# A change to a kernel

A Trainium2 kernel in Tile. Each change is traced through the code before it is run; then its result is given, and at the end why.

## The inputs

From the reference program:

~~~python
D_MODEL = 1024
BATCH = 1
SEQ = 512
DEPTH = 1
MEM_LEN = 256
POOL_WINDOWS = (2, 4, 8, 16)
POOL_GROUPS = 4
POOL_GROUP_DIM = D_MODEL // 8
POOL_DIM = POOL_GROUPS * POOL_GROUP_DIM
MLA_HEADS = 8
QK_NOPE_DIM = 128
QK_ROPE_DIM = 64
V_HEAD_DIM = 128
Q_LORA_RANK = 384
KV_LORA_RANK = 256
MLA_V_DIM = MLA_HEADS * V_HEAD_DIM
ROPE_THETA = 10000.0
Q_BLOCK = 128
XATTN_HEADS = 4
XATTN_HEAD_DIM = 128
XATTN_DIM = XATTN_HEADS * XATTN_HEAD_DIM
N_BRANCHES = 3
IN_SPLIT_SIZES = (POOL_DIM, Q_LORA_RANK, KV_LORA_RANK, QK_ROPE_DIM, XATTN_DIM, N_BRANCHES * D_MODEL)
D_IN = sum(IN_SPLIT_SIZES)
N_GROUPS = 4
EXPERTS_PER_GROUP = 8
N_EXPERTS = N_GROUPS * EXPERTS_PER_GROUP
TOP_K = 2
D_EXPERT = D_MODEL // 4
MOE_BLOCK = 128
RMS_EPS = 1e-6
NEG_INF = -1e30
kernel_name = "hybrid_pool_mla_memxattn_hmoe"
~~~

The reference program's inputs, by name, type and shape:

~~~text
x: float32 [1, 512, 1024]
mem: float32 [1, 256, 1024]
positions: int32 [1, 512]
mix_norm_g: float32 [1, 1024]
w_in: float32 [1, 1024, 4800]
gate_b: float32 [1, 3, 1024]
q_norm_g: float32 [1, 384]
w_uq: float32 [1, 384, 1536]
kv_norm_g: float32 [1, 256]
w_uk: float32 [1, 256, 1024]
w_uv: float32 [1, 256, 1024]
pool_w: float32 [1, 4, 128, 128]
pool_scale: float32 [1, 512]
mem_norm_g: float32 [1, 1024]
w_mem_kv: float32 [1, 1024, 1024]
w_br_pool: float32 [1, 512, 1024]
w_br_mla: float32 [1, 1024, 1024]
w_br_mem: float32 [1, 512, 1024]
w_out: float32 [1, 1024, 1024]
ffn_norm_g: float32 [1, 1024]
w_router_group: float32 [1, 1024, 4]
b_router_group: float32 [1, 4]
w_router_expert: float32 [1, 1024, 32]
b_router_expert: float32 [1, 32]
w_gate_e: float32 [1, 32, 1024, 256]
w_up_e: float32 [1, 32, 1024, 256]
w_down_e: float32 [1, 32, 256, 1024]
final_norm_g: float32 [1024]
~~~

## The kernel

This version passes the check below. Parts that the changes do not touch are left out, as marked.

~~~python
from contextlib import ExitStack
import numpy as np
import concourse.bass as bass
import concourse.tile as tile
from concourse import mybir
from concourse._compat import with_exitstack
F32 = mybir.dt.float32
F32R = mybir.dt.float32r
BF16 = mybir.dt.bfloat16
I32 = mybir.dt.int32
AF = mybir.ActivationFunctionType
OP = mybir.AluOpType
AX = mybir.AxisListType.X
PSUM = bass.MemoryType.PSUM
DRAM = bass.MemoryType.DRAM
T = 512
D = 1024
MEM = 256
KD = 8
HEADS = 8
XHEADS = 4
WINDOWS = (2, 4, 8, 16)
NG = 4
EPG = 8
NE = 32
DE = 256
CAP = 64
EPS = 1e-6
NEG = -1e30
C_IDENT, C_ONES, C_IOTA1, C_TOKS, C_IO4, C_IO32 = 0, 128, 256, 320, 448, 452
C_TOKID, C_TILE, C_INVF, C_SGN, C_CNT, C_END = 484, 488, 492, 493, 494, 558
B_IDENT, B_ONES, B_MASK, B_TRI = 0, 128, 256, 384
P_MIX, P_MEM, P_Q, P_KV, P_PS, P_GB, P_FFN, P_END = 0, 8, 16, 19, 21, 25, 49, 57
@with_exitstack
def trunk_and_moe(ctx, tc, a, out):
    nc = tc.nc
    v, s, g, pe = nc.vector, nc.scalar, nc.gpsimd, nc.tensor
    def pool(name, **kw):
        return tc.tile_pool(name=name, bufs=1, reuse_waits="tile", **kw)
    opened = []
    class Scope:
        def __init__(self, name, **kw):
            self.cm = pool(name, **kw)
            self.p = self.cm.__enter__()
            opened.append(self)
        def close(self):
            self.cm.__exit__(None, None, None)
            opened.remove(self)
    cst = Scope("cst").p
# ... lines 50 to 53 left out
    UA = UAs.p
    ACs = Scope("ac")
    AC = ACs.p
    UBs = Scope("ub")
    UB = UBs.p
# ... lines 59 to 62 left out
    PA = PAs.p
    n = [0]
    def nm(b):
        n[0] += 1
        return f"{b}{n[0]}"
    def at(dt=F32, shape=(128, 512)):
        return UA.tile(list(shape), dt, tag="u", name=nm("u"), bufs=8)
    def bt(dt=F32, shape=(128, 512)):
        return UB.tile(list(shape), dt, tag="u", name=nm("u"), bufs=5)
    def wt(tag, dt=F32R):
        return G2.tile([128, 1024], dt, tag=tag, name=nm(tag), bufs=3)
    def box():
        c = [W0.tile([128, 2, T], F32R, tag="e0", name=nm("box"), bufs=6) for _ in range(6)]
        return [x[:, i] for x in c for i in range(2)]
    def act(dt=F32):
        return AC.tile([128, 512], dt, tag="a", name=nm("a"), bufs=8)
    def gt(dt=F32, shape=(128, 512)):
        return G1.tile(list(shape), dt, tag="g", name=nm("g"), bufs=36)
    def mt(dt=F32, shape=(128, 512)):
        return G2.tile(list(shape), dt, tag="m", name=nm("m"), bufs=6)
    def rt(dt=F32, shape=(128, 1024)):
        return UA.tile(list(shape), dt, tag="r", name=nm("r"), bufs=3)
    def bank(p, tag, bufs, shape=(128, 512)):
        return p.tile(list(shape), F32, tag=tag, name=nm(tag), bufs=bufs)
    def mmb():
        return bank(PA, "mm", 4)
    K = cst.tile([128, C_END], F32, name="K")
    PR = cst.tile([128, P_END], F32, name="PR")
    KB = cst.tile([128, 512], BF16, name="KB")
    ident = K[:, C_IDENT:C_IDENT + 128]
    ones = K[:, C_ONES:C_ONES + 128]
    eps = cst.tile([128, 1], F32, name="eps")
    wr = cst.tile([128, KD, 36], F32, name="wr")
    brb = cst.tile([128, 36], F32, name="brb")
    sync = nc.sync
    def sub_lo(lo, x, hi, eng):
        eng.tensor_tensor(lo, x, hi.bitcast(F32), op=OP.subtract)
    def split(hi, lo, x, eng=None, scale=None):
        if scale is None:
            s.copy(hi, x)
            sub_lo(lo, x, hi, eng or v)
        else:
            s.activation(hi, x, AF.Copy, scale=scale)
            v.scalar_tensor_tensor(lo, x, scale, hi.bitcast(F32), op0=OP.mult, op1=OP.subtract)
    def rsqrt(dst, ms, inv):
        s.activation(dst, ms, AF.Sqrt, bias=eps[:, 0:1], scale=inv)
        v.reciprocal(dst, dst)
    GORDER = [(1, d) for d in range(KD)] + [(2, 0)] + [(0, d) for d in range(KD)] + [(2, d) for d in range(1, KD)]
# ... lines 111 to 126 left out
    LD = 3
    class Stream:
        raw, done, at = {}, {}, 0
        nload = nsplit = 0
        def cuts(self, c, cols):
            return (slice(0, 256), slice(256, cols)) if c == 0 else (slice(0, cols),)
        def load(self, upto):
            while self.nload < min(upto, len(chunks)):
                name, i, cols = chunks[self.nload]
                r = rt()
                for cs in self.cuts(self.nload, cols):
                    sync.dma_start(r[:, cs], a[name][i][:, cs])
                self.raw[self.nload] = r
                self.nload += 1
        def split(self, upto):
            while self.nsplit < min(upto, len(chunks)):
                c = self.nsplit
                self.load(c + 1)
                cols = chunks[c][2]
                r = self.raw.pop(c)
                hi, lo = wt("wh"), wt("wl")
                name = chunks[c][0]
                on_v = name == "w_o" or c < 2
                for cs in self.cuts(c, cols):
                    s.copy(hi[:, cs], r[:, cs])
                    sub_lo(lo[:, cs], r[:, cs], hi[:, cs], v if on_v else g)
                self.done[c] = (hi, lo)
                self.nsplit += 1
        def use(self, name, i, ahead=2):
            c = self.at
            assert chunks[c][:2] == (name, i), (chunks[c], name, i)
            self.at += 1
            self.split(c + 1 + ahead)
            self.load(self.nsplit + LD)
            return self.done.pop(c)
    WS = Stream()
    def mm3(ps, terms, start=True, stop=True):
        m = len(terms)
        for i, (lh, ll, rh, rl) in enumerate(terms):
            pe.matmul(ps, lhsT=lh, rhs=rh, start=start and i == 0, stop=False)
            pe.matmul(ps, lhsT=lh, rhs=rl, start=False, stop=False)
        for i, (lh, ll, rh, rl) in enumerate(terms):
            pe.matmul(ps, lhsT=ll, rhs=rh, start=False, stop=stop and i == m - 1)
    def kterms(w, rhs, n=KD, base=0):
        return [(w[0][:, (base + k) * 128:(base + k + 1) * 128], w[1][:, (base + k) * 128:(base + k + 1) * 128], rhs[k][0], rhs[k][1])
                for k in range(n)]
    late = []
    def defer(n, f):
        late.append([n, f])
    def tick():
        for e in late:
            e[0] -= 1
        for e in [e for e in late if e[0] <= 0]:
            late.remove(e)
            e[1]()
    order = tc.manual_schedule()
    order.__enter__()
    sync.dma_start(PR, a["params"])
    g.memset(eps, EPS)
    s.activation(brb[:, 0:1], eps, AF.Sqrt)
    wz = gt(BF16, (128, 512))
    v.memset(wz, 0.0)
    ps = mmb()
# ... lines 190 to 195 left out
    for k in range(KD):
        xrs.append(mt() if k < 6 else gt())
        sync.dma_start(xrs[k], a["xT"][:, k])
        if k == 0:
            WS.load(1)
        def square():
            sq, x = sqo.pop(0)
            s.activation(sq, x, AF.Square)
        xr = xrs[k]
        h, l = (xbox[2 * k], xbox[2 * k + 1]) if k < 6 else (bt(F32R), bt(F32R))
        gk = PR[:, P_MIX + k:P_MIX + k + 1]
        split(h, l, xr, scale=gk)
        if k == 0:
            WS.split(1)
        xs.append((h, l))
        sq = gt()
        if k % 2:
            sqo.append((sq, xr))
        else:
            g.tensor_tensor(sq, xr, xr, op=OP.mult)
        sqs.append(sq)
    WS.load(2)
    for sq in sqs[2::2]:
        g.tensor_tensor(sqs[0], sqs[0], sq, op=OP.add)
    WS.split(2)
    while sqo:
        square()
    sync.dma_start(K, a["consts"])
    acc = sqs[1]
    for sq in sqs[3::2] + sqs[:1]:
        v.tensor_tensor(acc, acc, sq, op=OP.add)
    rx = gt()
    def unit(name, i, rhs):
        w = WS.use(name, i)
        ps = mmb()
        mm3(ps, kterms(w, rhs))
        tick()
        return ps
    def inproj(c):
        return unit("w_in", c, xs)
    def scaled(ps, alloc, eng=None):
        z = alloc()
        v.tensor_tensor(z, ps, rx, op=OP.mult)
        return z
    def squared(z):
        q = gt()
        s.activation(q, z, AF.Square)
        return q
    def latent_norm(sq):
        ps = mmb()
        for i, q in enumerate(sq):
            pe.matmul(ps, lhsT=ones, rhs=q, start=i == 0, stop=i == len(sq) - 1)
        r = gt()
        rsqrt(r, ps, 1.0 / (128 * len(sq)))
        return r
    def latent_end(z, r, gcol, res):
        v.scalar_tensor_tensor(z, z, PR[:, gcol:gcol + 1], r, op0=OP.mult, op1=OP.mult)
        h, l = gt(F32R), gt(F32R)
        split(h, l, z, g)
        res.append((h, l))
    ms = []
    macc = [None]
    yd = dram.tile([2 * T, D], F32, name="yd")
    def clear_yd():
        z = gt()
        g.memset(z, 0.0)
        for i in range(2 * T // 128):
            for j in range(2):
                sync.dma_start(yd[i * 128:(i + 1) * 128, j * 512:(j + 1) * 512], z)
    def mem_prep(k2):
        mr = mrs[k2]
        h, l = at(F32R, (128, 2, MEM)), at(F32R, (128, 2, MEM))
        for j in range(2):
            split(h[:, j], l[:, j], mr[:, j], scale=PR[:, P_MEM + 2 * k2 + j:P_MEM + 2 * k2 + j + 1])
            ms.append((h[:, j], l[:, j]))
        sq = gt()
        s.activation(sq, mr.rearrange("p a b -> p (a b)"), AF.Square)
        if macc[0] is None:
            macc[0] = sq
        else:
            v.tensor_tensor(macc[0], macc[0], sq, op=OP.add)
    mrs = []
    for k2 in range(4):
        mrs.append(gt(F32, (128, 2, MEM)))
    p0 = inproj(0)
    for k2 in range(4):
        sync.dma_start(mrs[k2], a["memT"][:, 2 * k2:2 * k2 + 2])
    pwr = gt()
    sync.dma_start(pwr, a["pool_w"])
    p1 = inproj(1)
    ps = mmb()
    pe.matmul(ps, lhsT=ones, rhs=acc, start=True, stop=True)
    rsqrt(rx, ps, 1.0 / D)
    sync.dma_start(wr, a["w_r"])
    v.tensor_tensor(wr, wr, PR[:, P_FFN:P_FFN + KD].unsqueeze(2).broadcast_to([128, KD, 36]), op=OP.mult)
    sync.dma_start(brb, a["b_r"].broadcast_to([128, 36]))
    kb, pos, ang = gt(), gt(I32), gt()
    sync.dma_start(kb, a["consts_b"])
    sync.dma_start(pos, a["positions"].broadcast_to([128, T]))
    s.copy(KB, kb)
    v.tensor_copy(ang, pos)
    v.tensor_scalar(ang, ang, K[:, C_INVF:C_INVF + 1], None, op0=OP.mult)
    ckv, cq = [], []
    p2 = inproj(2)
    zk = [scaled(p0, gt), scaled(p1, gt)]
    sk = [squared(z) for z in zk]
    p3 = inproj(3)
    mem_prep(0)
    zq = [scaled(p2, gt)]
    sq_ = [squared(zq[0])]
    p4 = inproj(4)
    mem_prep(1)
    zq.append(scaled(p3, gt))
    sq_.append(squared(zq[1]))
    rk = latent_norm(sk)
    p5 = inproj(5)
    zq.append(scaled(p4, gt))
    sq_.append(squared(zq[2]))
    for i in range(2):
        latent_end(zk[i], rk, P_KV + i, ckv)
    clear_yd()
    yp = [None] * 4
    pw = gt(F32R), gt(F32R)
    split(*pw, pwr, g)
    kr = None
    rm = gt()
    rmp = cst.tile([128, 2], F32, name="rmp")
    for gi, w in enumerate(WINDOWS):
        pu = inproj(6 + gi)
        if gi == 0:
            kr = scaled(p5, gt)
            rq = latent_norm(sq_)
            mem_prep(2)
        if gi == 1:
            mem_prep(3)
            v.tensor_tensor(macc[0][:, :MEM], macc[0][:, :MEM], macc[0][:, MEM:], op=OP.add)
        u = scaled(pu, mt)
        if gi == 3:
            st = mmb()
# ... lines 335 to 351 left out
        v.scalar_tensor_tensor(cur, cur, 1.0 / w, u, op0=OP.mult, op1=OP.subtract)
        h, l = gt(F32R), gt(F32R)
        defer(2, lambda h=h, l=l, cur=cur: split(h, l, cur, g))
        def mix(gi=gi, h=h, l=l):
            ps = mmb()
            sl = slice(gi * 128, (gi + 1) * 128)
            mm3(ps, [(pw[0][:, sl], pw[1][:, sl], h, l)])
            yh, yl = gt(F32R), gt(F32R)
            split(yh, yl, ps, scale=PR[:, P_PS + gi:P_PS + gi + 1])
            yp[gi] = (yh, yl)
        defer(5, mix)
# ... lines 363 to 365 left out
    def softmax(S, w):
        st4 = cst.tile([128, 4], F32, tag="st4", name=nm("st4"), bufs=6)
        v.reduce_max(st4[:, 0:1], S[:, :w], axis=AX, negate=True)
        P = mt()
        s.activation(P[:, :w], S[:, :w], AF.Exp, bias=st4[:, 0:1], accum_out=st4[:, 1:2])
        def finish():
            v.reciprocal(st4[:, 2:3], st4[:, 1:2])
            v.tensor_scalar(P[:, :w], P[:, :w], st4[:, 2:3], None, op0=OP.mult)
        return P, finish
    def ptile():
        return UB.tile([128, 1664], F32R, tag="pt", name=nm("pt"), bufs=2)
    gates = [[None] * KD for _ in range(3)]
    gext = []
    def gate_alloc(b, d):
        if b == 1:
            return act()
        if b == 0:
            return at()
        if d == 0:
            return bt()
        if d <= 5:
            return gt()
        if not gext:
            gext.append(ptile())
        return gext[0][:, (d - 6) * 512:(d - 5) * 512].bitcast(F32)
    sig = []
    def gate_units():
        for b, d in GORDER:
            w = WS.use("w_in", 14 + b * 8 + d)
            ps = mmb()
            tm = kterms(w, xs)
            for k, (lh, ll, rh, rl) in enumerate(tm):
                pe.matmul(ps, lhsT=lh, rhs=rh, start=k == 0, stop=False)
                pe.matmul(ps, lhsT=lh, rhs=rl, start=False, stop=False)
                if k == 5:
                    yield
            for k, (lh, ll, rh, rl) in enumerate(tm):
                pe.matmul(ps, lhsT=ll, rhs=rh, start=False, stop=k == KD - 1)
            t = gate_alloc(b, d)
            v.tensor_tensor(t, ps, rx, op=OP.mult)
            gates[b][d] = t
            c = P_GB + b * 8 + d
            f = (lambda t=t, c=c: s.activation(t, t, AF.Sigmoid, bias=PR[:, c:c + 1]))
            if sig is not None and mem_busy[0]:
                sig.append(f)
            else:
                f()
            yield
    mem_busy = [False]
    GU = gate_units()
    def fill():
        next(GU, None)
        tick()
    km = []
    for h_ in range(XHEADS):
# ... lines 421 to 427 left out
        v.tensor_tensor(t[:, :MEM], ps[:, :MEM], rm[:, :MEM], op=OP.mult)
        kk = gt(F32R)
        split(kk[:, :MEM], kk[:, MEM:], t[:, :MEM])
        km.append(kk)
    vps = [mmb(), mmb()]
    for c in range(4):
# ... lines 434 to 436 left out
        for j in range(2):
            js = slice(j * 128, (j + 1) * 128)
            mm3(vps[j], [(ms[2 * c + i][0][:, js], ms[2 * c + i][1][:, js], w[0][:, i * 512:(i + 1) * 512], w[1][:, i * 512:(i + 1) * 512])
                         for i in range(2)], start=c == 0, stop=c == 3)
    vm = []
    for j in range(2):
        h, l = gt(F32R), gt(F32R)
        split(h, l, vps[j], scale=rmp[:, j:j + 1])
        vm.append((h, l))
    mem_busy[0] = True
    xq = []
    for h_ in range(XHEADS):
        z = scaled(inproj(10 + h_), mt)
        h, l = at(F32R), at(F32R)
        split(h, l, z, scale=128.0 ** -0.5)
        xq.append((h, l))
    ym = []
    for h_ in range(XHEADS):
# ... lines 455 to 457 left out
        for i in range(4):
            S = bank(PA, "s", 2)
            qs = slice(i * 128, (i + 1) * 128)
            mm3(S[:, :MEM], [(qh[:, qs], ql[:, qs], km[h_][:, :MEM], km[h_][:, MEM:])])
            P, fin = softmax(S, MEM)
            Ps.append(P)
# ... lines 464 to 466 left out
        for i in range(4):
            qs = slice(i * 128, (i + 1) * 128)
            tp = bank(PA, "tp", 2, (128, 4, 128))
            for j in range(2):
                pe.transpose(tp[:, j], Ps[i][:, j * 128:(j + 1) * 128], ident)
            dh = ph[:, :1024].rearrange("p (j q) -> p j q", j=2)[:, :, qs]
            dl = pl[:, :1024].rearrange("p (j q) -> p j q", j=2)[:, :, qs]
            split(dh, dl, tp[:, 0:2])
            if i % 2:
                fill()
# ... lines 477 to 484 left out
    TWO_PI = 2.0 * np.pi
    c1 = 6.28125
    c2 = 2029.0 / 2 ** 20
    c3 = float(TWO_PI - c1 - c2)
    MAGIC = 12582912.0
    PI_LO = 3.1415925
    def table(quarter):
        t, m = gt(), mt()
        v.tensor_scalar(m, ang, 1.0 / TWO_PI, 0.25 * quarter, op0=OP.mult, op1=OP.add)
        v.tensor_scalar(m, m, MAGIC, -MAGIC, op0=OP.add, op1=OP.add)
        v.scalar_tensor_tensor(t, m, -c1, ang, op0=OP.mult, op1=OP.add)
        v.scalar_tensor_tensor(t, m, -c2, t, op0=OP.mult, op1=OP.add)
        v.scalar_tensor_tensor(t, m, -c3, t, op0=OP.mult, op1=OP.add)
        v.tensor_scalar(t, t, float(np.pi / 2) * quarter, PI_LO, op0=OP.add, op1=OP.min)
        v.tensor_scalar(t, t, -PI_LO, None, op0=OP.max)
        return t
    def swap(src):
        b = mt()
        for q in range(4):
            o = (q ^ 1) * 32
            s.copy(b[q * 32:(q + 1) * 32], src[o:o + 32])
        return b
# ... lines 507 to 517 left out
    K2, kl = gt(F32R), gt(F32R)
# ... lines 519 to 528 left out
    def proj_r(p):
# ... lines 530 to 537 left out
        def rest():
            A, B = Q2[p]
            s.activation(A[0:64], x[0:64], AF.Copy, scale=scale)
            s.activation(B[64:128], x[64:128], AF.Copy, scale=scale)
            v.scalar_tensor_tensor(A[64:128], x[0:64], scale, A[0:64].bitcast(F32), op0=OP.mult, op1=OP.subtract)
            v.scalar_tensor_tensor(B[0:64], x[64:128], scale, B[64:128].bitcast(F32), op0=OP.mult, op1=OP.subtract)
        defer(3, rest)
    part = gates[0]
    for d in range(KD):
        w = WS.use("w_bpm", d)
        res = []
        for j, y in enumerate((yp, ym)):
            ps = mmb()
            mm3(ps, kterms(w, y, 4, 4 * j))
# ... lines 552 to 560 left out
    W = {}
    def sizes(e):
        if e % 6 < 5:
            return tuple((c, 2) for c in range(0, 12, 2))
        return tuple((c, 2) for c in range(0, 6, 2)) + tuple((c, 1) for c in range(6, 12))
    def piece(e, c, n_):
        if e % 6 < 4:
            p, q, b = (W0, "e0", 6) if e % 6 == 0 else (W1, "e1", 18)
            return p.tile([128, 2, T], F32, tag=q, name=nm("e"), bufs=b)
        if n_ == 1:
            return mt().unsqueeze(1)
        t = wt("wl", F32) if e % 6 == 5 else wt("wh", F32) if 2 <= c < 8 else rt()
        return t.rearrange("p (a b) -> p a b", b=T)
    def load_expert(e, lo=0, hi=12):
        if e >= NE:
            return
        if lo == 0:
            W[e] = [None] * 12
        for c, n_ in sizes(e):
            if lo <= c < hi:
                t = piece(e, c, n_)
                sync.dma_start(t, a["w_e"][e, :, c * T:(c + n_) * T].rearrange("p (k f) -> p k f", f=T))
                W[e][c:c + n_] = [t[:, j] for j in range(n_)]
    def proj_v(p, half, w):
        if half == 0:
            V[p] = []
        ps = mmb().rearrange("p (a b) -> p a b", a=2)
        for i in range(2):
            ts_ = slice((2 * half + i) * 128, (2 * half + i + 1) * 128)
            mm3(ps[:, i], [(ckv[k][0][:, ts_], ckv[k][1][:, ts_], w[0][:, k * 256:(k + 1) * 256], w[1][:, k * 256:(k + 1) * 256])
                           for k in range(2)])
        if p % 2:
            h, l = bt(F32R), bt(F32R)
        else:
            h, l = hbox[8 + 2 * half], hbox[9 + 2 * half]
        h, l = (e.rearrange("p (a b) -> p a b", a=2) for e in (h, l))
        split(h, l, ps)
        V[p] += [(h[:, 0], l[:, 0]), (h[:, 1], l[:, 1])]
    def proj_q(h_, part):
        if part == 0:
            QK[h_] = [WS.use("w_qk", h_, 1 if h_ % 2 else 2), mmb()]
        w, ps = QK[h_][:2]
        mm3(ps, kterms(w, cq, 3)[part:part + 1], start=part == 0, stop=part == 2)
        if part == 2:
            qh, ql = hbox[4 * (h_ % 2)], hbox[4 * (h_ % 2) + 1]
            split(qh, ql, ps, scale=scale)
            QK[h_] = [qh, ql, w]
    def proj_k(h_):
        w = QK[h_].pop()
        ps = mmb()
        mm3(ps, kterms(w, ckv, 2, 3))
        kh, kl_ = hbox[4 * (h_ % 2) + 2], hbox[4 * (h_ % 2) + 3]
        split(kh, kl_, ps)
        QK[h_] += [kh, kl_]
    def scores(h_, i):
        qh, ql, kh, kl_ = QK[h_]
        A = Q2[h_ // 2][h_ % 2]
        rb = slice((h_ % 2) * 64, (h_ % 2) * 64 + 64)
        w = (i + 1) * 128
        qs = slice(i * 128, w)
        S = bank(PA, "s", 2)
        mm3(S[:, :w], [(qh[:, qs], ql[:, qs], kh[:, :w], kl_[:, :w])], stop=False)
        pe.matmul(S[:, :w], lhsT=A[:, qs], rhs=K2[:, :w], start=False, stop=False)
        pe.matmul(S[:, :w], lhsT=A[rb, qs], rhs=kl[rb, :w], start=False, stop=False)
        pe.matmul(S[:, i * 128:w], lhsT=KB[:, 0:128], rhs=KB[:, B_MASK:B_MASK + 128], start=False, stop=True)
        P, fin = softmax(S, w)
        PT[h_, i] = P
        defer(1, fin)
    def trans(h_, i):
        P = PT.pop((h_, i))
        if i == 3:
            PT[h_] = (ptile(), ptile())
        ph, pl = PT[h_]
        tp = bank(PA, "tp", 2, (128, 4, 128))
        for j in range(i + 1):
            pe.transpose(tp[:, j], P[:, j * 128:(j + 1) * 128], ident)
        split(score_blocks(ph, i), score_blocks(pl, i), tp[:, :i + 1])
    def mix_v(h_):
        ph, pl = PT.pop(h_)
        vv = V[h_ // 2]
        ps = mmb()
        hs = slice((h_ % 2) * 128, (h_ % 2) * 128 + 128)
        for n_, (vi, p) in enumerate(((0, ph), (1, ph), (0, pl))):
            for j in range(4):
                pe.matmul(ps[:, j * 128:], lhsT=vv[j][vi][:, hs], rhs=p[:, 512 * j:512 * j + T - j * 128],
                          start=n_ == 0 and j == 0, stop=n_ == 2 and j == 3)
        h, l = gt(F32R), gt(F32R)
        split(h, l, ps)
        yb[h_] = (h, l)
    hbox = box()
# ... lines 651 to 658 left out
    bl = {}
    def lat(d, ks, stop=False):
        if d not in bl:
            bl[d] = (WS.use("w_bl", d, 0 if d < 3 else 2), mmb())
        w, ps = bl[d]
        tm = [(w[0][:, k * 128:(k + 1) * 128], w[1][:, k * 128:(k + 1) * 128], yb[k][0], yb[k][1]) for k in ks]
        mm3(ps, tm, start=ks[0] == 0, stop=stop)
    SEQ = "S3 Q0 Q1 S2 t0 Q2 K S1 T3 PV T2 V S0 T1".split()
    L7 = {"Q0": [(0, [0])], "Q1": [(0, [1])], "Q2": [(0, [2])], "K": [(0, [3, 4])], "V": [(0, [5]), (1, [0, 1])]}
    for h_ in range(HEADS):
        for op in SEQ:
            k, i = op[0], op[1:]
            if k == "S":
                scores(h_, int(i))
            elif k == "t":
                if h_:
                    trans(h_ - 1, int(i))
                continue
            elif k == "T":
                trans(h_, int(i))
                continue
            elif k == "P":
                if h_:
                    mix_v(h_ - 1)
            elif h_ == HEADS - 1:
                for d, ks in L7[op]:
                    lat(d, ks)
            elif k == "Q":
                proj_q(h_ + 1, int(i))
                if i != "2":
                    continue
            elif k == "K":
                proj_k(h_ + 1)
            elif k == "V" and h_ % 2:
                p = (h_ + 1) // 2
                wv[p] = WS.use("w_v", p)
                proj_v(p, 0, wv[p])
            elif k == "V":
                proj_v(h_ // 2, 1, wv.pop(h_ // 2))
            tick()
            if (h_, op) in ((6, "V"), (7, "K")):
                WS.split(WS.nsplit + 1)
                WS.load(WS.nsplit + LD)
    lat(0, [6])
    rest = [int(x[1]) for x in SEQ if x[0] == "t"]
    lat(1, [2, 3])
    for x in rest[:-1]:
# ... lines 706 to 715 left out
    def merge(d):
        ps = bl[d][1]
        t = mt()
        v.tensor_tensor(t, ps, gates[1][d], op=OP.mult)
        v.tensor_tensor(t, t, part[d], op=OP.add)
        gates[1][d] = part[d] = None
        h, l = act(F32R), at(F32R)
        split(h, l, t, v if d == KD - 1 else g)
        merged.append((h, l))
# ... lines 725 to 733 left out
    W1 = Scope("w1", side="right").p
    xd = dram.tile([T, D], F32, name="xd")
# ... lines 736 to 751 left out
    def logits(d, xr):
        for t in range(4):
            pe.matmul(lgs[:, t, 0:36], lhsT=xr[:, t * 128:(t + 1) * 128], rhs=wr[:, d], start=d == 0, stop=d == KD - 1)
    def warm(n):
        ps = bank(PB, "mm", 2)
        for i in range(n):
            pe.matmul(ps, lhsT=KB[:, 0:128], rhs=KB, start=True, stop=True)
    def row_sums(sq):
        st = bank(PB, "mm", 2, (128, 4))
        for t in range(4):
            pe.matmul(st[:, t:t + 1], lhsT=sq[:, t * 128:(t + 1) * 128], rhs=ones[:, 0:1], start=True, stop=True)
        return st
    def turn_x(d, xr):
        tp = bank(PB, "tr", 2, (128, 4, 128))
        for t in range(4):
            pe.transpose(tp[:, t], xr[:, t * 128:(t + 1) * 128], ident)
        return tp
    def keep_x(d, tp):
        s.copy(ACC[:, :, d], tp)
        if d in (3, 6, 7):
            e = {3: 0, 6: 4, 7: 7}[d]
            for t in range(4):
                s.dma_start(xd[t * 128:(t + 1) * 128, e * 128:(d + 1) * 128], ACC[:, t, e:d + 1].rearrange("p a b -> p (a b)"))
    bl.clear()
    ACC = W1.tile([128, 4, KD, 128], F32, name="ACC")
    PAs.close()
    PBs = Scope("pb", space=PSUM)
    PB = PBs.p
# ... lines 780 to 782 left out
    XB = W1.tile([128, 3, T], F32, name="XB")
    def load_x(d):
        if d < KD:
            xrs.append(XB[:, d % 3])
            sync.dma_start(xrs[d], a["xT"][:, d])
    load_x(0)
    for d in range(KD):
# ... lines 790 to 800 left out
        if d == KD - 2:
            msq = cst.tile([128, 4], F32, name="msq")
# ... lines 803 to 806 left out
        else:
            g.tensor_tensor(sq, xr, xr, op=OP.mult)
            if ssum is None:
                ssum = sq
            else:
                g.tensor_tensor(ssum, ssum, sq, op=OP.add)
        if d in (1, 3, 5):
# ... lines 814 to 823 left out
    r2 = cst.tile([128, 4], F32, name="r2")
# ... lines 825 to 827 left out
    ACs.close()
    C2 = Scope("c2").p
    def ct2(dt=F32):
        return C2.tile([128, 1024], dt, tag="y", name=nm("y"), bufs=3)
    XG = [ct2(), XB[:, 0:2].rearrange("p a b -> p (a b)")]
# ... lines 833 to 835 left out
    L = R1[:, :, 0:36]
    v.tensor_tensor(L, lgs[:, :, 0:36], r2.unsqueeze(2).broadcast_to([128, 4, 36]), op=OP.mult)
    v.tensor_tensor(L, L, brb.unsqueeze(1).broadcast_to([128, 4, 36]), op=OP.add)
    sm = sm[:, 0:64].rearrange("p (a b) -> p a b", b=4)
    def bc(x, *shape):
        while len(x.shape) < len(shape):
            x = x.unsqueeze(len(x.shape))
        return x.broadcast_to(list(shape))
    def row(c, w):
        return K[:, c:c + w].unsqueeze(1).broadcast_to([128, 4, w])
    def first_max(dst, x, tmp, mx, ix, c, w, op=OP.is_equal):
        v.tensor_reduce(mx, x, axis=AX, op=OP.max)
        v.tensor_tensor(tmp, x, bc(mx, 128, 4, w), op=OP.is_equal)
        v.scalar_tensor_tensor(tmp, tmp, -100.0, row(c, w), op0=OP.mult, op1=OP.add)
        v.tensor_reduce(ix, tmp, axis=AX, op=OP.min)
        v.tensor_tensor(dst, tmp, bc(ix, 128, 4, w), op=op)
    Lg = L[:, :, 0:4]
    og = R2[:, 0, 8:24].rearrange("p (t a) -> p t a", a=4)
    tg = R2[:, :, 4:8]
    first_max(og, Lg, tg, sm[:, 0], sm[:, 1], C_IO4, 4, OP.not_equal)
    Le = R2[:, :, 32:64]
    v.scalar_tensor_tensor(Le.rearrange("p t (a b) -> p t a b", a=4), og.unsqueeze(3).broadcast_to([128, 4, 4, 8]), NEG,
                           L[:, :, 4:36].rearrange("p t (a b) -> p t a b", a=4), op0=OP.mult, op1=OP.add)
    A1 = R2[:, :, 64:96]
# ... lines 860 to 864 left out
    Ab = cst.tile([128, 4, NE], BF16, name="Ab")
    v.tensor_tensor(Ab, A1, A2, op=OP.add)
    cps = bank(PB, "mm", 2, (128, 4, 32))
    for t in range(4):
        for j in range(t):
            pe.matmul(cps[:, t], lhsT=KB[:, B_ONES:B_ONES + 128], rhs=Ab[:, j], start=j == 0, stop=False)
        pe.matmul(cps[:, t], lhsT=KB[:, B_TRI:B_TRI + 128], rhs=Ab[:, t], start=t == 0, stop=True)
    code = cst.tile([128, 4, NE], F32, name="code")
    v.scalar_tensor_tensor(code, cps, 1.0, Ab, op0=OP.add, op1=OP.mult)
    PBs.close()
    PC = Scope("pc", space=PSUM).p
    iota = K[:, C_IOTA1:C_IOTA1 + CAP].unsqueeze(1).unsqueeze(1)
    toks = K[:, C_TOKS:C_TOKS + 128].unsqueeze(1).broadcast_to([128, 4, 128])
    HALF = (slice(0, CAP), slice(CAP, 2 * CAP))
    def ut(shape, dt=F32):
        return at(dt, shape)
    class Pair:
        def __init__(self, p, cd, inf, wts=None, scattered=False):
            self.cd, self.inf, self.wts, self.xe, self.scattered = cd, inf, wts, [], scattered
            self.XG = XG[p % 2]
        def onehot(self):
            self.P = C2.tile([128, 4, 128], F32R, tag="P", name=nm("P"), bufs=2)
            v.tensor_tensor(self.P.rearrange("p t (a b) -> p t a b", b=CAP), iota.broadcast_to([128, 4, 2, CAP]),
                            self.cd.unsqueeze(3).broadcast_to([128, 4, 2, CAP]), op=OP.is_equal)
        def by_slot(self, x, w):
            ips = bank(PC, "at", 1, (128, w))
            for t in range(4):
                pe.matmul(ips, lhsT=self.P[:, t], rhs=x[:, t], start=t == 0, stop=t == 3)
            return ips
        def fetch(self, tok):
            ix = cst.tile([128, 1], I32, tag="ix", name=nm("ix"), bufs=2)
            v.tensor_scalar(ix, tok, float(T), None, op0=OP.add)
            g.indirect_dma_start(out=self.XG, out_offset=None, in_=xd[:, :], in_offset=bass.IndirectOffsetOnAxis(ap=ix[:, :1], axis=0),
                                 bounds_check=T - 1, oob_is_err=False)
        def turn_x(self, c):
            ps = bank(PC, "xe", 2, (128, 4, 128))
            for j in range(4):
                k = 4 * c + j
                pe.transpose(ps[:, j], self.XG[:, k * 128:(k + 1) * 128], ident)
            x = ut((128, 4, 128))
            for j in range(4):
                k = P_FFN + 4 * c + j
                s.activation(x[:, j], ps[:, j], AF.Copy, scale=PR[:, k:k + 1])
            self.xe.append(x)
        def info(self):
            ips = self.by_slot(self.inf, 10)
            it = cst.tile([128, 12], F32, tag="it", name=nm("it"), bufs=5)
            v.tensor_copy(it[:, 0:10], ips)
            v.tensor_tensor(it[:, 10:11], it[:, 4:5], it[:, 5:6], op=OP.add)
            for b, r in enumerate(HALF):
                v.tensor_tensor(it[r, 11:12], it[r, b:b + 1], it[r, b + 2:b + 3], op=OP.add)
            self.it, self.rs, self.wt = it, it[:, 10:11], it[:, 11:12]
            if self.scattered:
                self.to = cst.tile([128, 1], I32, tag="to", name=nm("to"), bufs=5)
                for b, r in enumerate(HALF):
                    v.tensor_scalar(self.to[r], it[r, 8 + b:9 + b], float(2 * T), None, op0=OP.add)
        def where(self):
            tk = cst.tile([128, 4], F32, tag="tk", name=nm("tk"), bufs=2)
            v.tensor_scalar(tk, K[:, C_TILE:C_TILE + 4], self.it[:, 6:7], -1.0, op0=OP.subtract, op1=OP.mult)
            self.PT = ut((128, 4, 128), F32R)
            v.tensor_tensor(self.PT, toks, tk.unsqueeze(2).broadcast_to([128, 4, 128]), op=OP.is_equal)
        def up(self, k):
            if k == 0:
                self.gu = bank(PC, "gu", 2)
            gu = self.gu
            for b, r in enumerate(HALF):
                pe.matmul(gu[r], lhsT=self.xe[k // 4][:, k % 4, r], rhs=self.wts[b][k], start=k == 0, stop=k == KD - 1)
            if k == KD - 1:
                self.a = ut((128, 512))
                s.activation(self.a[:, 0:256], gu[:, 0:256], AF.Silu, scale=self.rs)
                v.scalar_tensor_tensor(self.a[:, 0:256], gu[:, 256:512], self.rs, self.a[:, 0:256], op0=OP.mult, op1=OP.mult)
        def turn(self):
            tp = bank(PC, "at", 1, (128, 2, 128))
            for j in range(2):
                pe.transpose(tp[:, j], self.a[:, j * 128:(j + 1) * 128], ident)
            self.aT = self.a[:, 256:512].rearrange("p (a b) -> p a b", a=2)
            s.copy(self.aT, tp)
        def down(self, Y=None, mid=None):
            ys = []
            if self.scattered:
                y = ct2()
                for hf in range(2):
                    hs = slice(hf * 512, (hf + 1) * 512)
                    ps = self.down_half(hf)
                    if hf:
                        v.tensor_scalar(y[:, hs], ps, self.wt, None, op0=OP.mult)
                    else:
                        s.activation(y[:, hs], ps, AF.Copy, scale=self.wt)
                g.indirect_dma_start(out=yd[:, :], out_offset=bass.IndirectOffsetOnAxis(ap=self.to[:, :1], axis=0), in_=y, in_offset=None,
                                     bounds_check=2 * T - 1, oob_is_err=False)
                return
            for hf in range(2):
                ys.append(self.down_half(hf))
            wt = self.wt
            self.y = (ct2(F32R), ct2(F32R)) if Y is None else Y
            for hf in range(2):
                hs = slice(hf * 512, (hf + 1) * 512)
                s.activation(self.y[0][:, hs], ys[hf], AF.Copy, scale=wt)
                if hf and mid:
                    mid()
                v.scalar_tensor_tensor(self.y[1][:, hs], ys[hf], wt, self.y[0][:, hs].bitcast(F32), op0=OP.mult, op1=OP.subtract)
        def down_half(self, hf):
            y = bank(PC, "y", 2)
            for k in range(2):
                for b, r in enumerate(HALF):
                    pe.matmul(y[r], lhsT=self.aT[:, k, r], rhs=self.wts[b][8 + 2 * k + hf], start=k == 0, stop=k == 1)
            return y
    def combine(i, *qs):
        t, hs = i // 2, slice((i % 2) * 512, (i % 2) * 512 + 512)
        cb = bank(PC, "cb", 1) if i % 2 else bank(PC, "xe", 2)
        for n_, q in enumerate(qs):
            for j in range(2):
                pe.matmul(cb, lhsT=q.PT[:, t], rhs=q.y[j][:, hs], start=n_ == 0 and j == 0, stop=n_ == len(qs) - 1 and j == 1)
        dst = ACC[:, t].rearrange("p a b -> p (a b)")[:, hs]
        v.tensor_tensor(dst, dst, cb, op=OP.add)
    NP = NE // 2
    tokr = cst.tile([128, 4, 2], F32R, name="tokr")
    v.tensor_copy(tokr, bc(K[:, C_TOKID:C_TOKID + 4], 128, 4, 2))
    SC = NP - 3
    PP = [Pair(p, code[:, :, 2 * p:2 * p + 2], None, scattered=p < SC) for p in range(NP)]
    PP[0].onehot()
    PP[0].fetch(PP[0].by_slot(tokr, 2)[:, 0:1])
    PP[1].onehot()
    ips = PP[1].by_slot(tokr, 2)
    ps = bank(PC, "y", 2)
    for i in range(8):
        pe.matmul(ps, lhsT=KB[:, 0:128], rhs=KB, start=True, stop=True)
    PP[0].turn_x(0)
    PP[0].turn_x(1)
    PP[1].fetch(ips[:, 0:1])
    t4 = R1[:, :, 36:40]
    v.tensor_tensor(t4, Lg, bc(sm[:, 0], 128, 4, 4), op=OP.subtract)
    s.activation(t4, t4, AF.Exp)
    v.tensor_reduce(sm[:, 6], t4, axis=AX, op=OP.add)
    v.tensor_tensor(sm[:, 7], sm[:, 4], sm[:, 2], op=OP.subtract)
    s.activation(sm[:, 8], sm[:, 7], AF.Exp)
    s.activation(sm[:, 12], sm[:, 8], AF.Silu)
    v.scalar_tensor_tensor(sm[:, 9], sm[:, 8], 1.0, sm[:, 6], op0=OP.add, op1=OP.mult)
    v.reciprocal(sm[:, 10], sm[:, 9])
    v.tensor_tensor(sm[:, 11], sm[:, 10], sm[:, 8], op=OP.mult)
    Wd = R1[:, :, 96:128]
    v.tensor_tensor(t32, A1, bc(sm[:, 10], 128, 4, 32), op=OP.mult)
    v.tensor_tensor(Wd, A2, bc(sm[:, 11], 128, 4, 32), op=OP.mult)
    v.tensor_tensor(Wd, Wd, t32, op=OP.add)
    tok = K[:, C_TOKID:C_TOKID + 4]
    INF = W1.tile([128, 4, NE // 2, 10], F32R, name="INF")
    def pairs(x):
        return x.rearrange("p t (a b) -> p t a b", b=2)
    v.tensor_copy(INF[:, :, :, 0:2], pairs(Wd))
# ... lines 1014 to 1023 left out
    nt = cst.tile([128, NE // 2 + 2], F32, name="nt")
    flag = cst.tile([128, 1], I32, name="flag")
    v.reduce_max(nt[:, 0:16], mps.rearrange("p (a b) -> p a b", b=2), axis=AX)
    v.reduce_max(nt[:, 16:17], nt[:, 0:16], axis=AX)
    v.tensor_scalar(flag, nt[:, 16:17], float(CAP), None, op0=OP.is_gt)
    for p in range(NP):
        PP[p].inf = INF[:, :, p]
    def overflow():
        cdd = dram.tile([NP, 128, 4, 2], F32, name="cdd")
        ind = dram.tile([NP, 128, 4, 10], F32, name="ind")
        ntd = dram.tile([128, NP], F32, name="ntd")
        for t in range(4):
            sync.dma_start(cdd[:, :, t].rearrange("a p b -> p a b"), pairs(code)[:, t])
            sync.dma_start(ind[:, :, t].rearrange("a p b -> p a b"), INF[:, t].bitcast(F32))
        sync.dma_start(ntd, nt[:, 0:16])
        with tc.For_i(0, NP, 1) as p:
            ct = cst.tile([128, 2], F32, name="ct")
            sync.dma_start(ct[:, 0:1], ntd[:, bass.ds(p, 1)])
            more = cst.tile([128, 1], I32, name="more")
            v.tensor_scalar(more, ct[:, 0:1], float(CAP), None, op0=OP.is_gt)
            with tc.If(nc.values_load(more[0:1, 0:1], min_val=0, max_val=1) > 0):
                cd = cst.tile([128, 4, 2], F32, name="cd")
                fr = cst.tile([128, 4, 10], F32, name="fr")
                inf = cst.tile([128, 4, 10], F32R, name="inf")
                sync.dma_start(cd, cdd[bass.ds(p, 1)].rearrange("a p t b -> p (a t) b"))
                sync.dma_start(fr, ind[bass.ds(p, 1)].rearrange("a p t b -> p (a t) b"))
                v.tensor_copy(inf, fr)
                wts = []
                for b in range(2):
                    src = a["w_e"].rearrange("(q two) p f -> q two p f", two=2)[bass.ds(p, 1), b].rearrange("a p f -> p (a f)")
                    wts.append([])
                    for c, n_ in sizes(1):
                        t = piece(1, c, n_)
                        sync.dma_start(t, src[:, c * T:(c + n_) * T].rearrange("p (k f) -> p k f", f=T))
                        wts[b] += [t[:, j] for j in range(n_)]
                left = cst.tile([128, 8], F32, name="left")
                v.tensor_scalar(left[:, 0:7], K[:, C_IOTA1:C_IOTA1 + 7], float(CAP), ct[:, 0:1], op0=OP.mult, op1=OP.is_lt)
                v.reduce_sum(left[:, 7:8], left[:, 0:7], axis=AX)
                last = cst.tile([128, 1], I32, name="last")
                v.tensor_scalar(last, left[:, 7:8], 1.0, None, op0=OP.add)
                with tc.For_i(1, nc.values_load(last[0:1, 0:1], min_val=2, max_val=8), 1):
                    v.tensor_scalar(cd, cd, -float(CAP), None, op0=OP.add)
                    q = Pair(1, cd, inf, wts)
                    q.onehot()
                    q.info()
                    q.fetch(q.it[:, 6:7])
                    q.where()
                    q.turn_x(0)
                    q.turn_x(1)
                    for k in range(KD):
                        q.up(k)
                    q.turn()
                    q.down((wt("wh"), wt("wl")))
                    for i in range(8):
                        combine(i, q)
    def load(p, lo, hi):
        for e in (2 * p, 2 * p + 1):
            load_expert(e, lo, hi)
    SEQ0 = "U0 U1 U2 U3 U4 U5 U6 o2 j0 U7 j1 x0 i2 o3 x1".split()
    SEQM = "o U0 c U1 j c U2 t w U3 c x0 U4 c D U5 c x1 U6 c f U7 c".split()
    todo = []
    rb = []
    for p, q in enumerate(PP):
        q.wts = [W.pop(2 * p), W.pop(2 * p + 1)]
        if p == NP - 2:
            gf = XG[0]
            sync.dma_start(gf, a["final_g"].broadcast_to([128, D]))
        last = p == NP - 1
        for op in (SEQ0 if p == 0 else SEQM):
            if op[0] == "U":
                k = int(op[1])
                q.up(k)
                if k % 2:
                    load(p + 3, k - 1, k + 1)
            elif op == "c" and todo:
                todo.pop(0)()
            elif op[0] == "x" and not last:
                PP[p + 1].turn_x(int(op[1]))
            elif op == "w" and p >= SC:
                q.where()
            elif op[0] in "ojif" and p + 3 < NP:
                for n_ in [int(op[1])] if p == 0 else [p + 3] if p > 1 or op == "o" else [3, 4]:
                    if op[0] == "o":
                        PP[n_].onehot()
                    if op[0] in "ij":
                        PP[n_].info()
                    if op[0] in "if":
                        PP[n_].fetch(PP[n_].it[:, 6:7])
            elif op == "t":
                PP[p - 1].turn()
            elif op == "D":
                PP[p - 1].down()
                load(p + 2, 8, 12)
                if p > SC:
                    todo += [lambda i=i, q=PP[p - 1]: combine(i, q) for i in range(8)]
                if p == NP - 2:
                    for t in range(4):
                        for r_ in range(2):
                            rb.append(W1.tile([128, 2, T], F32, tag="e1", name=nm("rb"), bufs=18))
                            sync.dma_start(rb[-1], yd[r_ * T + t * 128:r_ * T + (t + 1) * 128].rearrange("p (a b) -> p a b", b=T))
                if last:
                    for i, y in enumerate(rb):
                        x = ACC[:, i // 2].rearrange("p a b -> p (a b)")
                        v.tensor_tensor(x, x, y.rearrange("p a b -> p (a b)"), op=OP.add)
    while todo:
        todo.pop(0)()
    q.turn()
    order.__exit__(None, None, None)
    with tc.If(nc.values_load(flag[0:1, 0:1], min_val=0, max_val=1) > 0):
        overflow()
    order = tc.manual_schedule()
    order.__enter__()
    junk = rt()
    fs = cst.tile([128, 4, 4], F32, name="fs")
    def close(t, hf):
        combine(2 * t + hf, q)
        x = ACC[:, t].rearrange("p a b -> p (a b)")
        hs = slice(hf * 512, hf * 512 + 512)
        s.activation(junk[:, hs], x[:, hs], AF.Square, accum_out=fs[:, t, hf:hf + 1])
        if hf == 0:
            g.tensor_scalar(fs[:, t, 2:3], fs[:, t, 0:1], 1.0 / D, EPS, op0=OP.mult, op1=OP.add)
            g.tensor_tensor(x[:, hs], x[:, hs], gf[:, hs], op=OP.mult)
            return
        s.activation(fs[:, t, 3:4], fs[:, t, 1:2], AF.Sqrt, bias=fs[:, t, 2:3], scale=1.0 / D)
    def scale(t):
        x = ACC[:, t].rearrange("p a b -> p (a b)")
        r = fs[:, t, 3:4]
        v.reciprocal(r, r)
        s.activation(x[:, :512], x[:, :512], AF.Copy, scale=r)
        v.scalar_tensor_tensor(x[:, 512:], x[:, 512:], r, gf[:, 512:], op0=OP.mult, op1=OP.mult)
        (sync if t % 2 else s).dma_start(out[0, t * 128:(t + 1) * 128], x)
    def mid():
        s.activation(fs[:, 0, 0:1], q.y[0][:, 1023:1024].bitcast(F32), AF.Sqrt, bias=eps[:, 0:1], scale=0.0)
        close(0, 0)
# ... lines 1158 to 1168 left out
def score_blocks(t, i):
    b = t[:, 128 * i:128 * i + 128]
    return bass.AP(tensor=b.tensor, offset=b.offset, ap=[list(b.ap[0]), [384, i + 1], [1, 128]])
def layout(i):
# ... lines 1173 to 1187 left out
    c[:, C_INVF] = np.tile(invf, 4)
    c[:, C_SGN] = np.tile(np.repeat(np.array([-1.0, 1.0]), 32), 2)
    for gi, w in enumerate(WINDOWS):
        c[:, C_CNT + 16 * gi:C_CNT + 16 * (gi + 1)] = np.float32(w) / np.minimum(np.arange(16) + 1, w).astype(np.float32)
    def cols(x, m):
        return x.reshape(m, 128).T
    p = np.concatenate([cols(i["mix_norm_g"], 8), cols(i["mem_norm_g"], 8), cols(i["q_norm_g"], 3), cols(i["kv_norm_g"], 2),
                        cols(i["pool_scale"], 4), cols(i["gate_b"], 24), cols(i["ffn_norm_g"], 8)], axis=1)
    def ktile(w):
        return w.reshape(-1, 128, w.shape[1]).transpose(1, 0, 2)
    def mtiles(w, m):
        k = w.shape[0] // 128
        return f(w.reshape(k, 128, m, 128).transpose(2, 1, 0, 3).reshape(m, 128, k * 128))
# ... lines 1201 to 1233 left out
def kernel(**inputs):
    import concourse.bacc as bacc
    from concourse.bass_utils import run_bass_kernel_spmd
    arrays = layout({k: np.asarray(x) for k, x in inputs.items()})
    nc = bacc.Bacc("TRN2", target_bir_lowering=False, num_devices=1)
    aps = {k: nc.dram_tensor(f"in_{k}", x.shape, mybir.dt.from_np(x.dtype), kind="ExternalInput").ap() for k, x in arrays.items()}
    out = nc.dram_tensor("out_0_dram", (1, T, D), F32, kind="ExternalOutput").ap()
    with tile.TileContext(nc) as tc:
        trunk_and_moe(tc, aps, out)
    r = run_bass_kernel_spmd(nc, [{f"in_{k}": x for k, x in arrays.items()}], core_ids=[0])
    return r.results[0]["out_0_dram"]
~~~

## The check

Each version is built for the chip and then run in the instruction-level simulator with its race detector on. The run must end, and the outputs must be finite and agree with the reference within bounds. A version can fail by a data race, a semaphore race, a deadlock, NaN or inf, wrong values, a read of memory that it has not written, or a refusal by the build. The simulator fills memory that was never written with NaN and refuses most reads of bytes that still belong to an earlier tile. Tile gives a tile its slot at its first write; tiles of one tag take their slots in the order in which the code first writes them, while other ready work may be reordered; a deadlock over slots is found when the kernel is built.

## Change 1, to the kernel above

~~~diff
--- before.py
+++ after.py
@@ -256,12 +256,6 @@
     ms = []
     macc = [None]
     yd = dram.tile([2 * T, D], F32, name="yd")
-    def clear_yd():
-        z = gt()
-        g.memset(z, 0.0)
-        for i in range(2 * T // 128):
-            for j in range(2):
-                sync.dma_start(yd[i * 128:(i + 1) * 128, j * 512:(j + 1) * 512], z)
     def mem_prep(k2):
         mr = mrs[k2]
         h, l = at(F32R, (128, 2, MEM)), at(F32R, (128, 2, MEM))
@@ -313,7 +307,6 @@
     sq_.append(squared(zq[2]))
     for i in range(2):
         latent_end(zk[i], rk, P_KV + i, ckv)
-    clear_yd()
     yp = [None] * 4
     pw = gt(F32R), gt(F32R)
     split(*pw, pwr, g)
@@ -390,8 +383,14 @@
         return gext[0][:, (d - 6) * 512:(d - 5) * 512].bitcast(F32)
     sig = []
     def gate_units():
-        for b, d in GORDER:
+        z = cst.tile([128, 64], F32, name="z")
+        g.memset(z, 0.0)
+        for n_, (b, d) in enumerate(GORDER):
             w = WS.use("w_in", 14 + b * 8 + d)
+            if n_ >= 8:
+                n_ -= 8
+                dst = yd[n_ // 2 * 128:(n_ // 2 + 1) * 128, n_ % 2 * 512:(n_ % 2 + 1) * 512].rearrange("p (a b) -> p a b", b=64)
+                sync.dma_start(dst, z.unsqueeze(1).broadcast_to([128, 8, 64]))
             ps = mmb()
             tm = kterms(w, xs)
             for k, (lh, ll, rh, rl) in enumerate(tm):
@@ -615,13 +614,12 @@
     def scores(h_, i):
         qh, ql, kh, kl_ = QK[h_]
         A = Q2[h_ // 2][h_ % 2]
-        rb = slice((h_ % 2) * 64, (h_ % 2) * 64 + 64)
         w = (i + 1) * 128
         qs = slice(i * 128, w)
         S = bank(PA, "s", 2)
         mm3(S[:, :w], [(qh[:, qs], ql[:, qs], kh[:, :w], kl_[:, :w])], stop=False)
         pe.matmul(S[:, :w], lhsT=A[:, qs], rhs=K2[:, :w], start=False, stop=False)
-        pe.matmul(S[:, :w], lhsT=A[rb, qs], rhs=kl[rb, :w], start=False, stop=False)
+        pe.matmul(S[:, :w], lhsT=A[:, qs], rhs=kl[:, :w], start=False, stop=False)
         pe.matmul(S[:, i * 128:w], lhsT=KB[:, 0:128], rhs=KB[:, B_MASK:B_MASK + 128], start=False, stop=True)
         P, fin = softmax(S, w)
         PT[h_, i] = P
@@ -883,7 +881,7 @@
             self.cd, self.inf, self.wts, self.xe, self.scattered = cd, inf, wts, [], scattered
             self.XG = XG[p % 2]
         def onehot(self):
-            self.P = C2.tile([128, 4, 128], F32R, tag="P", name=nm("P"), bufs=2)
+            self.P = ut((128, 4, 128), F32R) if self is PP[2] else C2.tile([128, 4, 128], F32R, tag="P", name=nm("P"), bufs=2)
             v.tensor_tensor(self.P.rearrange("p t (a b) -> p t a b", b=CAP), iota.broadcast_to([128, 4, 2, CAP]),
                             self.cd.unsqueeze(3).broadcast_to([128, 4, 2, CAP]), op=OP.is_equal)
         def by_slot(self, x, w):
@@ -980,7 +978,7 @@
     NP = NE // 2
     tokr = cst.tile([128, 4, 2], F32R, name="tokr")
     v.tensor_copy(tokr, bc(K[:, C_TOKID:C_TOKID + 4], 128, 4, 2))
-    SC = NP - 3
+    SC = NP // 2
     PP = [Pair(p, code[:, :, 2 * p:2 * p + 2], None, scattered=p < SC) for p in range(NP)]
     PP[0].onehot()
     PP[0].fetch(PP[0].by_slot(tokr, 2)[:, 0:1])
@@ -992,6 +990,8 @@
     PP[0].turn_x(0)
     PP[0].turn_x(1)
     PP[1].fetch(ips[:, 0:1])
+    PP[2].onehot()
+    PP[2].fetch(PP[2].by_slot(tokr, 2)[:, 0:1])
     t4 = R1[:, :, 36:40]
     v.tensor_tensor(t4, Lg, bc(sm[:, 0], 128, 4, 4), op=OP.subtract)
     s.activation(t4, t4, AF.Exp)
@@ -1079,10 +1079,14 @@
     def load(p, lo, hi):
         for e in (2 * p, 2 * p + 1):
             load_expert(e, lo, hi)
-    SEQ0 = "U0 U1 U2 U3 U4 U5 U6 o2 j0 U7 j1 x0 i2 o3 x1".split()
-    SEQM = "o U0 c U1 j c U2 t w U3 c x0 U4 c D U5 c x1 U6 c f U7 c".split()
+    SEQ0 = "U0 U1 U2 U3 U4 U5 U6 j0 U7 j1 j2 x0 o x1 j f".split()
+    SEQM = "o U0 c a U1 j c U2 c t w U3 c a x0 U4 c D U5 c a x1 U6 c f U7 c a".split()
     todo = []
     rb = []
+    def read_back(i):
+        y = W1.tile([128, 2, T], F32, tag="e1", name=nm("rb"), bufs=18)
+        sync.dma_start(y, yd[i % 2 * T + i // 2 * 128:i % 2 * T + i // 2 * 128 + 128].rearrange("p (a b) -> p a b", b=T))
+        rb.append((ACC[:, i // 2].rearrange("p a b -> p (a b)"), y.rearrange("p a b -> p (a b)")))
     for p, q in enumerate(PP):
         q.wts = [W.pop(2 * p), W.pop(2 * p + 1)]
         if p == NP - 2:
@@ -1095,20 +1099,25 @@
                 q.up(k)
                 if k % 2:
                     load(p + 3, k - 1, k + 1)
+                    if p == NP - 3:
+                        read_back(k // 2)
             elif op == "c" and todo:
                 todo.pop(0)()
+            elif op == "a" and p > NP - 3 and rb:
+                x, y = rb.pop(0)
+                v.tensor_tensor(x, x, y, op=OP.add)
             elif op[0] == "x" and not last:
                 PP[p + 1].turn_x(int(op[1]))
             elif op == "w" and p >= SC:
                 q.where()
-            elif op[0] in "ojif" and p + 3 < NP:
-                for n_ in [int(op[1])] if p == 0 else [p + 3] if p > 1 or op == "o" else [3, 4]:
-                    if op[0] == "o":
-                        PP[n_].onehot()
-                    if op[0] in "ij":
-                        PP[n_].info()
-                    if op[0] in "if":
-                        PP[n_].fetch(PP[n_].it[:, 6:7])
+            elif op[0] in "ojf" and p + 3 < NP:
+                n_ = int(op[1]) if len(op) > 1 else p + 3
+                if op[0] == "o":
+                    PP[n_].onehot()
+                if op[0] == "j":
+                    PP[n_].info()
+                if op[0] == "f":
+                    PP[n_].fetch(PP[n_].it[:, 6:7])
             elif op == "t":
                 PP[p - 1].turn()
             elif op == "D":
@@ -1117,14 +1126,8 @@
                 if p > SC:
                     todo += [lambda i=i, q=PP[p - 1]: combine(i, q) for i in range(8)]
                 if p == NP - 2:
-                    for t in range(4):
-                        for r_ in range(2):
-                            rb.append(W1.tile([128, 2, T], F32, tag="e1", name=nm("rb"), bufs=18))
-                            sync.dma_start(rb[-1], yd[r_ * T + t * 128:r_ * T + (t + 1) * 128].rearrange("p (a b) -> p a b", b=T))
-                if last:
-                    for i, y in enumerate(rb):
-                        x = ACC[:, i // 2].rearrange("p a b -> p (a b)")
-                        v.tensor_tensor(x, x, y.rearrange("p a b -> p (a b)"), op=OP.add)
+                    for i in range(4, 8):
+                        read_back(i)
     while todo:
         todo.pop(0)()
     q.turn()
~~~

### Trace

1. The diff, in order.
- `clear_yd` and its call go. They held one `gt` tile and 16 DMAs into `yd`.
- `gate_units` gains a `cst` tile `z` [128,64], a memset on `g`, and 16 zeroing DMAs on `sync`.
- `scores`: the `kl` matmul now takes all 128 rows.
- `onehot`: PP[2] takes a UA "u" slot instead of C2 "P".
- `SC` goes from 13 to 8.
- PP[2].onehot and fetch move before the router weights.
- SEQ0, SEQM, `read_back`, the "a" op and the dispatch change. They touch tags "e1", "y", "it", "P", "u", and ACC.

2. Zeroing coverage. `GORDER` has 8+1+8+7 = 24 entries. Trips 0..7 issue nothing. Trip 8 gives n_=0, rows 0:128, columns 0:512. Trip 15 gives n_=7, rows 384:512, columns 512:1024. Trip 23 gives n_=15, rows 896:1024, columns 512:1024. All 1024x1024 elements are named once. Source and destination are both [128,8,64]. The step of 0 is on the source, which may repeat; the destination has none. `g.memset(z, 0.0)` precedes every reader, and `z` is never rewritten. The part-0 and part-2 gates are in the last 16 trips and all are needed by the merge, so the generator has to reach trip 23.

3. Does a late zero overwrite scattered data? The scatters come in the expert phase and write the same DRAM tile `yd`, so Tile orders this write-after-write. The removed block took one `gt` slot and its waits; only its own 16 readers depended on it.

4. Space: `z` adds 256 bytes per partition in `cst`. The other pools keep their declared bufs. The total cannot be formed from the printed lines.

5. `scores`. For an even head, `A[0:64]` is the rounded part and `A[64:128]` the remainder; for an odd head they are swapped. The old slice used rows 0:64 for even heads and 64:128 for odd ones, so both halves of `kl` were already read and must hold finite data. The full product adds remainder times `kl`, which is the missing tiny term if both halves hold the same low part, as the old use by either parity requires. `A[:, qs]` was already read whole against `K2`. Contracting 128 rows is legal, and the output bank and flags are unchanged.

6. PP[2].onehot. `self is PP[2]` is evaluated only after PP exists, and is false for the overflow `Pair`. The shape (128,4,128) F32R is 2 KiB, as for the other "u" tiles. Its `by_slot` uses the single "at" bank. The previous occupant `ips` is last read by `PP[1].fetch(ips[:, 0:1])`, which comes earlier on `v`, so the PE wait can be met. "ix" has 2 slots; the third use waits for PP[0]'s gather, which needs nothing later.

7. XG reuse. PP[2] gathers into XG[0]; both PP[0].turn_x calls precede it. In SEQ0, "f" fetches PP[3] into XG[1], after x0 and x1 have turned PP[1]. At p=1, x0 and x1 turn PP[2] before "f" fetches PP[4] into XG[0]. At p=12, "f" fetches PP[15] into XG[1], after PP[13] has been turned. Could a skipped row leave NaN for PP[2]? XG[0] has the same prior contents PP[2] inherited before.

8. Are all pairs served? PP[0], PP[1] and PP[2] are fetched early and get info by j0, j1, j2. p=0 does 3, p=1 does 4, and p=12 does 15. `inf` is assigned before the loop. For "P", PP[3] needs P0, freed after j0, and PP[4] needs P1, freed after j1. "it" has 5 slots: 0..3 at p=0, 4 at p=1, and it5 at p=2 after PP[0].down at p=1. "to" behaves the same for pairs 0..7.

9. "u" has 8 slots. During p=0: xe0 2, P2 1, a0 1, xe1 2, making 6. During a middle trip p=10 at "x0": xe10 2, a9, PT8, PT9, PT10, first xe11, making 7. The fifth "c" ends PT8 and D ends a9. At U7 there are xe10's second tile, xe11 2, PT9, PT10 and a10, within 8. Before the loop, P2 joins xe0 and whatever R1, R2, sm and t32 occupy. Those allocations are left out; even four of them would give 7.

10. Tag "y" has 3 slots, XG[0] keeping one. With SC=8, pair 8 is the first that is not scattered. At p=8 "w" writes PT8. At p=9 D runs PP[8].down, taking both slots, and queues 8 combines. SEQM has "c" after U5, U6, U7: 3 run. At p=10 the "c" ops before D number U0, U1, U2, U3, U4 = 5. So 8 are finished before PP[9].down writes its `ct2` tiles. At p=15, three run after D and `while todo` drains five. No wait points forward.

11. PP[7].down at p=8 is scattered and `p > SC` is false, so nothing queues without a PT. At p=9, PP[8] has y and PT. The split is consistent.

12. "e1" has 18 slots. At p=13 it holds e26, e27, e31's four upper pieces and e25's down pieces: 6+6+4+2 = 18. Is `read_back(0)` stuck? U1 has just finished the k=0,1 pieces of e26 and e27, freeing two slots; `read_back(1)` follows U3, which frees two more. D then loads e31's two down pieces; at least two slots are free. PP[12].down frees e25's two before `read_back(2)` and (3). Even if slots went strictly in age order, the owners would be e26c0, e27c0, e26c2, e27c2, e25c8, e25c10, each finished by then. At p=14 D, four more come from e26 and e27 pieces already done.

13. `read_back(i)` reads row i%2·512 + i//2·128 and pairs it with ACC tile i//2: i=0 gives 0, i=3 gives 640 with tile 1, i=7 gives 896 with tile 3. The last scatter is PP[7]'s at p=8, before the first read at p=13, and Tile orders the read after it through `yd`; a DMA that reads what an earlier one wrote needs that completion wait, by the Trainium skill's "DMA: Bandwidth & Descriptors". "a" occurs 4 times in SEQM: p=14 adds 0..3 and p=15 adds 4..7. All eight adds precede `close`. They share `v` and ACC with `combine`, and Tile tracks both.

14. Dispatch: "a" or "c" falling through matches none of the later branches. The names `n_`, `x`, `y` and `rb` collide with nothing read later; `rb` in `scores` was local.

15. Weighing: no fault was reached. The riskiest new access is the pair of "y" tiles rewritten at every D from p=9, closed by five "c" before D and three after. What remains open is the 256 bytes in `cst` and the unseen "u" occupants before the loop. The forecast is that the version should pass.

Verdict before the run: it passes the check (chance of passing: 82 in 100).

### Result

The version passed the check. It also gave the right result on a Trainium2 chip.

## Why change 1 passed

A near version deadlocked:

~~~text
DeadlockException: Deadlock detected!
Tile y1290_6138 (needed by I-6140, InstActivation from kernel.py::960) is waiting for a slot of tag 'y' of pool 'c2' (bufs=3); all of that tag's slots are held by y1253_6003, y1254_6004, y896_4581.
Tile cb1308_6196 (needed by I-6197, InstMatmult from kernel.py::975) is waiting for a slot of tag 'cb' of pool 'pc' (bufs=1); all of that tag's slots are held by cb1300_6162.
[cut]
~~~

From that version to this one:

~~~diff
--- before.py
+++ after.py
@@ -1081,5 +1081,5 @@
             load_expert(e, lo, hi)
     SEQ0 = "U0 U1 U2 U3 U4 U5 U6 j0 U7 j1 j2 x0 o x1 j f".split()
-    SEQM = "o U0 c a U1 j c U2 t w U3 c a x0 U4 c D U5 c a x1 U6 c f U7 c a".split()
+    SEQM = "o U0 c a U1 j c U2 c t w U3 c a x0 U4 c D U5 c a x1 U6 c f U7 c a".split()
     todo = []
     rb = []
~~~

The easiest place to break is the backlog of `combine` calls. `SC = NP // 2` makes pairs 8 to 15 unscattered, and each `D` from p=9 queues eight. The new `SEQM` has five `c` before `D` and three after, so PP[8]'s eight are issued before PP[9].down writes its two `y` tiles, and the same holds at every later `D`.

The near version lacks the `c` after U2: four before and three after, seven against eight. Counted from the code, the calls left at `D` are 1 at p=10, 2 at p=11 and 3 at p=12. One or two leftovers likely still resolve, because PE can run them while `s` waits. With three (i=5, 6, 7), both 5 and 7 need the single `cb` slot. The `v` add that frees the first stands behind down's `v.scalar_tensor_tensor`, which needs the `y` slots. The message shows this: `y1290_6138` waits, and `cb1308_6196` waits on `cb1300_6162`. `y896_4581` is likely XG[0], and the other two holders the earlier pair's tiles; the message names no pair.

The kernel before the change also had seven `c`, but `SC = NP - 3` queued PP[13] and PP[14] only, so one call was left at one `D`. The deciding rule comes from the code's bufs and order, confirmed by the message.

The trace in hindsight. The forecast was right. Step 10 decided it, by counting five `c` before `D` and three after; steps 11 and 12 support it, and their counts hold when recounted. Step 9 counts one "u" tile too many at "x0" of p=10: the first `xe10` tile is last read by U3, so six are live, not seven, and its bound of 8 still holds. Step 5 rested on the left-out lines that fill `kl`, and step 9 on the unseen "u" occupants before the loop. The result settles both, and also the 256 bytes of `z` in `cst` left open in step 4. Step 10 did not explore how many leftover calls would be tolerated; the near version's failure bears on that.

To carry over. When a change lengthens a run of iterations that each queue deferred work, count calls queued against calls issued per iteration; a deficit of one that was harmless once accumulates until a single-slot PSUM tag and the tiles it reads wait on each other.
